# Gate/up stage of the FFN: software-pipelined operand forms, re-banked PSUM accumulators, and pinned issue order on all engines

A Trainium2 kernel in Tile, reviewed for correctness before it was run.

## The reference

~~~python
import math
import jax, jax.numpy as jnp
from jax import lax
import numpy as np
D_MODEL = 1024
BATCH = 1
SEQ = 1024
DEPTH = 1
MEM_LEN = 256
RET_HEADS = 8
RET_DK = 64
RET_DV = 64
RET_CHUNK = 128
RET_WIDTH = RET_HEADS * RET_DV
RET_THETA_BASE = 10000.0
DIFF_HEADS = 4
DIFF_DQK = 64
DIFF_DV = 2 * DIFF_DQK
DIFF_WIDTH = DIFF_HEADS * DIFF_DV
Q_BLOCK = 128
MIX_WIDTH = RET_WIDTH + DIFF_WIDTH
RET_QK_COLS = RET_HEADS * RET_DK
DIFF_QK_COLS = DIFF_HEADS * 2 * DIFF_DQK
IN_SIZES = (RET_QK_COLS, RET_QK_COLS, RET_WIDTH, RET_WIDTH, DIFF_QK_COLS, DIFF_QK_COLS, DIFF_WIDTH)
IN_COLS = 2 * RET_QK_COLS + 2 * RET_WIDTH + 2 * DIFF_QK_COLS + DIFF_WIDTH
XATTN_HEADS = 4
XATTN_DH = D_MODEL // XATTN_HEADS
FFN_HIDDEN = -(-(8 * D_MODEL) // (3 * 256)) * 256
EPS = 1e-6
kernel_name = "hymba_retention_diffattn_memxattn_swiglu"
def rms_norm(x, gain=None):
    xf = x.astype(jnp.float32)
    y = xf * lax.rsqrt(jnp.mean(xf * xf, axis=-1, keepdims=True) + EPS)
    if gain is not None:
        y = y * gain.astype(jnp.float32)
    return y.astype(x.dtype)
def rotary(x, pos):
    half = x.shape[-1] // 2
    inv = 1.0 / (RET_THETA_BASE ** jnp.linspace(0.0, 1.0, half, dtype=jnp.float32))
    ang = pos.astype(jnp.float32)[:, None] * inv[None, :]
    cos, sin = jnp.cos(ang), jnp.sin(ang)
    x1 = x[..., :half].astype(jnp.float32)
    x2 = x[..., half:].astype(jnp.float32)
    out = jnp.concatenate([x1 * cos - x2 * sin, x2 * cos + x1 * sin], axis=-1)
    return out.astype(x.dtype)
def retention_chunkwise(q, k, v):
    B, H, S, dk = q.shape
    dv = v.shape[-1]
    C = RET_CHUNK
    N = S // C
    log_g = jnp.log1p(-(2.0 ** (-5.0 - jnp.arange(H, dtype=jnp.float32))))
    idx = jnp.arange(C, dtype=jnp.float32)
    rel = idx[:, None] - idx[None, :]
    dmask = jnp.where(rel >= 0, jnp.exp(log_g[:, None, None] * jnp.maximum(rel, 0.0)), 0.0)
    zeta = jnp.exp(log_g[:, None] * (C - 1.0 - idx))
    xi = jnp.exp(log_g[:, None] * (idx + 1.0))
    g_chunk = jnp.exp(log_g * C)
    qc = q.reshape(B, H, N, C, dk)
    kc = k.reshape(B, H, N, C, dk)
    vc = v.reshape(B, H, N, C, dv)
    scores = jnp.einsum('bhncd,bhnjd->bhncj', qc, kc) * dmask[None, :, None]
    o_intra = jnp.einsum('bhncj,bhnjv->bhncv', scores, vc)
    kv = jnp.einsum('bhncd,bhncv->nbhdv', kc * zeta[None, :, None, :, None], vc).astype(jnp.float32)
    def step(R, kv_n):
        return R * g_chunk[None, :, None, None] + kv_n, R
    _, r_prev = lax.scan(step, jnp.zeros((B, H, dk, dv), jnp.float32), kv)
    o_inter = jnp.einsum('bhncd,nbhdv->bhncv', qc, r_prev) * xi[None, :, None, :, None]
    return (o_intra + o_inter).reshape(B, H, S, dv)
def diff_attention_causal(q, k, v, lam):
    B, H, _, S, dq = q.shape
    dv = v.shape[-1]
    nb = S // Q_BLOCK
    qb = q.reshape(B, H, 2, nb, Q_BLOCK, dq).transpose(3, 0, 1, 2, 4, 5)
    kpos = jnp.arange(S)
    scale = dq ** -0.5
    def block(args):
        q_blk, i = args
        qpos = i * Q_BLOCK + jnp.arange(Q_BLOCK)
        s = jnp.einsum('bhmqd,bhmkd->bhmqk', q_blk, k).astype(jnp.float32) * scale
        s = jnp.where(kpos[None, :] <= qpos[:, None], s, -jnp.inf)
        p = jax.nn.softmax(s, axis=-1)
        a = p[:, :, 0] - lam * p[:, :, 1]
        return jnp.einsum('bhqk,bhkd->bhqd', a.astype(v.dtype), v)
    o = lax.map(block, (qb, jnp.arange(nb)))
    return o.transpose(1, 2, 0, 3, 4).reshape(B, H, S, dv)
def setup_inputs(seed: int = 0) -> dict:
    key = jax.random.key(seed)
    ks = jax.random.split(key, 24)
    f32 = jnp.float32
    def w(k, shape, fan_in):
        return jax.random.normal(k, shape, f32) * (fan_in ** -0.5)
    def gain(k, shape):
        return 1.0 + 0.02 * jax.random.normal(k, shape, f32)
    L = DEPTH
    return {
        "x": jax.random.normal(ks[0], (BATCH, SEQ, D_MODEL), f32),
        "mem": jax.random.normal(ks[1], (BATCH, MEM_LEN, D_MODEL), f32),
        "norm_mix": gain(ks[2], (L, D_MODEL)),
        "w_in": w(ks[3], (L, D_MODEL, IN_COLS), D_MODEL),
        "diff_q_gain": gain(ks[4], (L, DIFF_DQK)),
        "diff_k_gain": gain(ks[5], (L, DIFF_DQK)),
        "diff_lambda": 0.1 * jax.random.normal(ks[6], (L, 4, DIFF_DQK), f32),
        "diff_subln": gain(ks[7], (L, DIFF_DV)),
        "group_scale": gain(ks[8], (L, MIX_WIDTH)),
        "w_out": w(ks[9], (L, MIX_WIDTH, D_MODEL), MIX_WIDTH),
        "norm_x": gain(ks[10], (L, D_MODEL)),
        "norm_mem": gain(ks[11], (L, D_MODEL)),
        "xq": w(ks[12], (L, D_MODEL, D_MODEL), D_MODEL),
        "xkv": w(ks[13], (L, D_MODEL, 2 * D_MODEL), D_MODEL),
        "xq_gain": gain(ks[14], (L, XATTN_DH)),
        "xk_gain": gain(ks[15], (L, XATTN_DH)),
        "xo": w(ks[16], (L, D_MODEL, D_MODEL), D_MODEL),
        "norm_ffn": gain(ks[17], (L, D_MODEL)),
        "w_gate": w(ks[18], (L, D_MODEL, FFN_HIDDEN), D_MODEL),
        "w_up": w(ks[19], (L, D_MODEL, FFN_HIDDEN), D_MODEL),
        "w_down": w(ks[20], (L, FFN_HIDDEN, D_MODEL), FFN_HIDDEN),
    }
def reference(x, mem, norm_mix, w_in, diff_q_gain, diff_k_gain, diff_lambda, diff_subln,
              group_scale, w_out, norm_x, norm_mem, xq, xkv, xq_gain, xk_gain, xo,
              norm_ffn, w_gate, w_up, w_down):
    B, S, D = x.shape
    M = mem.shape[1]
    pos = jnp.arange(S)
    split_at = list(np.cumsum(IN_SIZES)[:-1])
    for l in range(DEPTH):
        lam_init = 0.8 - 0.6 * math.exp(-0.3 * l)
        h = rms_norm(x, norm_mix[l])
        proj = h @ w_in[l]
        rq, rk, rv, rg, dq, dk, dv = jnp.split(proj, split_at, axis=-1)
        rq = rq.reshape(B, S, RET_HEADS, RET_DK).transpose(0, 2, 1, 3)
        rk = rk.reshape(B, S, RET_HEADS, RET_DK).transpose(0, 2, 1, 3)
        rv = rv.reshape(B, S, RET_HEADS, RET_DV).transpose(0, 2, 1, 3)
        rq = rotary(rq, pos)
        rk = rotary(rk, pos) * (RET_DK ** -0.5)
        o_ret = rms_norm(retention_chunkwise(rq, rk, rv).astype(x.dtype))
        o_ret = o_ret.transpose(0, 2, 1, 3).reshape(B, S, RET_WIDTH) * jax.nn.silu(rg)
        dq = dq.reshape(B, S, DIFF_HEADS, 2, DIFF_DQK).transpose(0, 2, 3, 1, 4)
        dk = dk.reshape(B, S, DIFF_HEADS, 2, DIFF_DQK).transpose(0, 2, 3, 1, 4)
        dv = dv.reshape(B, S, DIFF_HEADS, DIFF_DV).transpose(0, 2, 1, 3)
        dq = rms_norm(dq, diff_q_gain[l])
        dk = rms_norm(dk, diff_k_gain[l])
        lv = diff_lambda[l].astype(jnp.float32)
        lam = jnp.exp(jnp.sum(lv[0] * lv[1])) - jnp.exp(jnp.sum(lv[2] * lv[3])) + lam_init
        o_diff = diff_attention_causal(dq, dk, dv, lam)
        o_diff = rms_norm(o_diff, diff_subln[l]) * (1.0 - lam_init)
        o_diff = o_diff.transpose(0, 2, 1, 3).reshape(B, S, DIFF_WIDTH)
        mix = jnp.concatenate([o_ret, o_diff], axis=-1) * group_scale[l]
        x = x + mix @ w_out[l]
        h = rms_norm(x, norm_x[l])
        m = rms_norm(mem, norm_mem[l])
        q = (h @ xq[l]).reshape(B, S, XATTN_HEADS, XATTN_DH)
        k, v = jnp.split(m @ xkv[l], 2, axis=-1)
        k = k.reshape(B, M, XATTN_HEADS, XATTN_DH)
        v = v.reshape(B, M, XATTN_HEADS, XATTN_DH)
        q = rms_norm(q, xq_gain[l])
        k = rms_norm(k, xk_gain[l])
        s = jnp.einsum('bshd,bmhd->bhsm', q, k).astype(jnp.float32) * (XATTN_DH ** -0.5)
        p = jax.nn.softmax(s, axis=-1).astype(v.dtype)
        o = jnp.einsum('bhsm,bmhd->bshd', p, v).reshape(B, S, D)
        x = x + o @ xo[l]
        h = rms_norm(x, norm_ffn[l])
        x = x + (jax.nn.silu(h @ w_gate[l]) * (h @ w_up[l])) @ w_down[l]
    return x
_drawn_inputs = setup_inputs
def setup_inputs(seed=0):
    import zlib
    import numpy as np
    out = dict(_drawn_inputs(seed))
    spreads = {}
    factors = {'diff_q_gain': 6.183,
     'diff_k_gain': 5.316,
     'diff_subln': 5.216,
     'group_scale': 4.805,
     'norm_x': 8.0,
     'norm_mem': 8.0,
     'xq_gain': 8.0,
     'xk_gain': 8.0,
     'norm_ffn': 13.698}
    for name, (base, spread) in spreads.items():
        noise = np.random.default_rng([zlib.crc32(name.encode()), seed]).standard_normal(out[name].shape)
        drawn = base * np.exp(spread * noise) if base else spread * noise
        out[name] = __import__('jax').numpy.asarray(drawn.astype(out[name].dtype))
    for name, factor in factors.items():
        out[name] = (out[name] * factor).astype(out[name].dtype)
    return out
~~~

## The kernel before

This version passed the check below.

Parts that the change does not touch are left out, as marked.

~~~python
from contextlib import ExitStack
import numpy as np
import concourse.bacc as bacc
import concourse.bass as bass
import concourse.tile as tile
from concourse import bass_utils, mybir
F32 = mybir.dt.float32
F32R = mybir.dt.float32r
I32 = mybir.dt.int32
AF = mybir.ActivationFunctionType
ALU = mybir.AluOpType
AX = mybir.AxisListType
P = 128
S = 1024
D = 1024
NT = 8
KB = 8
M = 256
HID = 2816
NH = HID // P
EPS = 1e-6
MAGIC = 0x5F3759DF
NP = NH // 2
G_MIX, G_MEM, G_GS, G_SUB, G_DQ, G_DK, G_XQ, G_XK = 0, 8, 16, 24, 25, 26, 27, 29
NG = 31
U_RET, U_DIF, U_OUT, U_KV, U_XQ, U_XO, U_GU, U_DN = 0, 16, 28, 36, 52, 60, 68, 112
NU = 134
NW, NST, NT4, NH1, NH5, LEAD = 9, 3, 6, 12, 8, 4
AT_R = (0, 2, 3, 5)
AT_D = (0, 2, 3)
def body(ctx, tc, a, out):
    nc = tc.nc
    ve, sc, gp, sp = nc.vector, nc.scalar, nc.gpsimd, nc.sync
    class pe:
        @staticmethod
        def matmul(*args, **kw):
            return tc.keep_in_program_order(nc.tensor.matmul(*args, **kw))
        @staticmethod
        def transpose(*args, **kw):
            return tc.keep_in_program_order(nc.tensor.transpose(*args, **kw))
    cp = ctx.enter_context(tc.tile_pool(name="const", bufs=1))
    big = ctx.enter_context(tc.tile_pool(name="big", bufs=2))
    stp = ctx.enter_context(tc.tile_pool(name="stp", bufs=NST))
    up = ctx.enter_context(tc.tile_pool(name="up", bufs=NW))
    kvp = ctx.enter_context(tc.tile_pool(name="kvp", bufs=2))
    tp4 = ctx.enter_context(tc.tile_pool(name="tp4", bufs=NT4))
    sm = ctx.enter_context(tc.tile_pool(name="sm", bufs=2))
    drp = ctx.enter_context(tc.tile_pool(name="drp", bufs=1, space=bass.MemoryType.DRAM))
    ps_mm = ctx.enter_context(tc.tile_pool(name="ps_mm", bufs=2, space=bass.MemoryType.PSUM))
    ps_s = ctx.enter_context(tc.tile_pool(name="ps_s", bufs=2, space=bass.MemoryType.PSUM))
    ps_ms = ctx.enter_context(tc.tile_pool(name="ps_ms", bufs=2, space=bass.MemoryType.PSUM))
    def t4(name, dt=F32):
        return tp4.tile([P, 1024], dt, tag="t4", name=name)
    def kv8(name, dt=F32):
        return kvp.tile([P, 2, 1024], dt, tag="kv", name=name)
    def mm(name):
        return ps_mm.tile([P, 512], F32, tag="mm", name=name)
    def ms(name):
        return ps_ms.tile([P, 512], F32, tag="ms", name=name)
    def s2(name):
        return ps_s.tile([P, 1024], F32, tag="S", name=name)
    def small(n, tag, name):
        return sm.tile([P, n], F32, tag=tag, name=name)
    def bc(ap, n):
        return ap.unsqueeze(2).broadcast_to([ap.shape[0], ap.shape[1], n])
    def low(eng, dst, src, hi):
        eng.tensor_tensor(out=dst, in0=src, in1=hi.bitcast(F32), op=ALU.subtract)
    def raw(name):
        return stp.tile([P, 1024], F32, tag="st", name=name)
    ntp_ = [None]
    def unit(i, name, eng=None, pool=None, heng=None, stage=raw, pin=False):
        st = stage(f"st_{name}")
        sp.dma_start(st, a["w"][i])
        if pool is ntp_[0] and pool is not None:
            t = pool.tile([P, 2, 1024], F32R, tag="nt", name=f"u_{name}")
            hi, lo = t[:, 0], t[:, 1]
        else:
            hi, lo = ((pool or up).tile([P, 1024], F32R, tag="w", name=f"u{x}_{name}") for x in "hl")
        if heng is None:
            c = sc.copy(hi, st)
            if pin:
                tc.keep_in_program_order(c)
        else:
            heng.tensor_copy(hi, st)
        low(eng or gp, lo, st, hi)
        return hi, lo
    def mm3(ps, pairs, start=True, stop=True, **kw):
        n = len(pairs)
        for i, ((lh, ll), (rh, rl)) in enumerate(pairs):
            pe.matmul(ps, lh, rh, start=start and i == 0, stop=False, **kw)
            pe.matmul(ps, lh, rl, start=False, stop=False, **kw)
            pe.matmul(ps, ll, rh, start=False, stop=stop and i == n - 1, **kw)
    def mmf(ps, pairs):
        n = len(pairs)
        for i, (l, r) in enumerate(pairs):
            pe.matmul(ps, l, r, start=i == 0, stop=i == n - 1)
    def rsqrt(ss, n, mean, name):
        xh = small(32, "rs_x", f"rx_{name}")[:, :n]
        y = small(32, "rs_y", f"ry_{name}")[:, :n]
        w = small(32, "rs_w", f"rw_{name}")[:, :n]
        ve.tensor_scalar(out=xh, in0=ss, scalar1=-0.5 * mean, scalar2=-0.5 * EPS, op0=ALU.mult, op1=ALU.add)
        ve.tensor_scalar(out=ss, in0=ss, scalar1=mean, scalar2=EPS, op0=ALU.mult, op1=ALU.add)
        ve.tensor_scalar(out=y.bitcast(I32), in0=ss.bitcast(I32), scalar1=1, scalar2=None,
                         op0=ALU.logical_shift_right)
        ve.tensor_scalar(out=y.bitcast(I32), in0=y.bitcast(I32), scalar1=-1, scalar2=MAGIC,
                         op0=ALU.mult, op1=ALU.add)
        for it in range(3):
            if n == 1:
# ... lines 109 to 112 left out
            dst = ss if it == 2 else y
            ve.scalar_tensor_tensor(out=dst, in0=w, scalar=1.5, in1=y, op0=ALU.add, op1=ALU.mult)
    def halves(name):
        return [big.tile([P, KB, 2, 512], F32R, tag="A", name=f"{name}{h}") for h in range(2)]
# ... lines 117 to 121 left out
    c1 = p1.enter_context(tc.tile_pool(name="c1", bufs=1))
    h1p = p1.enter_context(tc.tile_pool(name="h1p", bufs=NH1))
    h5p = p1.enter_context(tc.tile_pool(name="h5p", bufs=NH5))
    uqp = p1.enter_context(tc.tile_pool(name="uqp", bufs=4))
    t4p = p1.enter_context(tc.tile_pool(name="t4p", bufs=3))
    def h1(name, dt=F32):
        return h1p.tile([P, 256], dt, tag="h1", name=name)
    def t4b(name):
        return t4p.tile([P, 1024], F32, tag="t4b", name=name)
    def h5(name):
        return h5p.tile([P, P], F32, tag="h5", name=name)
    def const(pool, name, shape, eng=sc):
        t = pool.tile(list(shape), F32, tag=name, name=name)
        eng.dma_start(t, a[name])
        return t
    gains = const(cp, "gains", (P, NG))
    lam_t = c1.tile([P, 384], F32, tag="lam", name="lam_t")
# ... lines 139 to 142 left out
    def load_part(kind, g, i):
        if kind == "r":
            return unit(U_RET + 4 * g + i, f"r{g}_{i}", eng=gp, pool=up if i else uqp, pin=True)
        return unit(U_DIF + 3 * g + i, f"d{g}_{i}", pool=uqp if i == 0 else up, pin=True)
    xst, xnt = {}, {}
    def load_xT(q, j, stage):
        st = stage(f"xs{q}_{j}")
        xst[q, j] = st.rearrange("p (k t) -> p k t", k=4)
        sp.dma_start(xst[q, j], a["xT"][:, 4 * j:4 * j + 4, 256 * q:256 * q + 256])
        if q:
            g = bc(gains[:, G_MIX + 4 * j:G_MIX + 4 * j + 4], 256)
            tc.keep_in_program_order(gp.tensor_tensor(out=xst[q, j], in0=xst[q, j], in1=g, op=ALU.mult))
    def load_x(t, stage):
        xnt[t] = stage(f"x_{t}")
        sp.dma_start(xnt[t], a["x"][t])
    def split_x(q, j):
        s3 = xst.pop((q, j))
        hv, o = xT[q // 2], 256 * (q % 2)
        if q:
            hi, lo = (hv[:, 4 * j:4 * j + 4, x, o:o + 256] for x in range(2))
            sc.copy(hi, s3)
            low(ve, lo, s3, hi)
            return
# ... lines 166 to 171 left out
    rstd = cp.tile([P, NT], F32, tag="rstd", name="rstd")
    rstd2 = cp.tile([P, NT], F32, tag="rstd2", name="rstd2")
    def token_norm(q):
        for t in (2 * q, 2 * q + 1):
            xt = xnt.pop(t)
            sc.activation(xt, xt, AF.Square, accum_out=rstd[:, t:t + 1])
        sl = rstd[:, 2 * q:2 * q + 2]
        with tc.high_priority():
            rsqrt(sl, 2, 1.0 / D, f"x{q}")
        ve.tensor_tensor(out=rstd2[:, 2 * q:2 * q + 2], in0=sl, in1=sl, op=ALU.mult)
    w0 = [unit(U_DIF, "d0_0", eng=ve, pool=uqp)]
    for j in range(2):
        load_xT(0, j, raw)
        split_x(0, j)
    w0 += [unit(U_DIF + i, f"d0_{i}", eng=ve, heng=ve, stage=t4) for i in (1, 2)]
    ones = const(cp, "ones", (P, 3))
    ident = const(cp, "ident", (P, P))
    tab = const(c1, "tab", (P, NT, 2, 32))
    causal = const(c1, "causal", (P, P))
    zeta = const(c1, "zeta", (P, 8))
    load_xT(1, 0, t4)
    load_xT(1, 1, t4)
    for t in range(2):
        load_x(t, t4)
    load_xT(2, 0, raw)
    load_xT(2, 1, raw)
    load_x(2, raw)
    load_x(3, t4)
    load_xT(3, 0, t4)
    load_xT(3, 1, t4)
    for t in range(4, 8):
        load_x(t, t4 if t < 7 else raw)
    gx = cp.tile([P, 11], F32, tag="gx", name="gx")
    ve.tensor_scalar(out=gx[:, 0:4], in0=gains[:, G_GS:G_GS + 4], scalar1=0.5, scalar2=None, op0=ALU.mult)
# ... lines 206 to 211 left out
    for i in range(2):
        r = c1.tile([P, P], F32, tag=f"R{i}", name=f"R{i}")
        gp.memset(r, 0.0)
        Rs.append(r)
    mix_d = drp.tile([KB, P, S], F32, tag="mix", name="mix_d")
    mixT = [None, None]
    def to_mix(om, kb, gain):
        mx = []
        def half(h, last):
            pt = ms(f"mt_{kb}_{h}")
            for t in range(4):
                pe.transpose(pt[:, t * P:t * P + P], om[:, (4 * h + t) * P:(4 * h + t + 1) * P], ident)
# ... lines 224 to 228 left out
            if h == 0:
                mx.append(t4(f"mx{kb}"))
            sc.activation(mx[0][:, 512 * h:512 * h + 512], pt, AF.Copy, scale=gain)
            if h == 1:
                sp.dma_start(mix_d[kb], mx[0])
        return [lambda last: half(0, last), lambda last: half(1, last)]
    log_g = np.log1p(-(2.0 ** (-5.0 - np.arange(8))))
    pend2, pend3 = [], []
    def cols(u, k, n, o=0, w=None):
        kk = 1024 // n
        b = n * (k % kk) + o
        w = n if w is None else w
        hi, lo = u[k // kk]
        return hi[:, b:b + w], lo[:, b:b + w]
    class Ret:
        def __init__(self, g, w):
            self.g, self.w = g, w
            self.msk = c1.tile([P, 2, P], F32, tag="msk", bufs=2, name=f"msk{g}")
            sp.dma_start(self.msk, a["msk"][:, g])
            self.xi = c1.tile([P, P], F32, tag="xi", bufs=2, name=f"xi{g}")
            sp.dma_start(self.xi, a["xi"][:, g])
            self.o, self.rg = t4b(f"ro{g}"), t4b(f"rg{g}")
            self.st = {}
        def gemm(self, t, i):
            if i == 0:
                self.ps = mm(f"g_r{self.g}_{t}")
            g, ps = self.g, self.ps
            mm3(ps, [(tok(xT, k, t), cols(self.w, k, 512)) for k in (2 * i, 2 * i + 1)], start=i == 0, stop=i == 3)
# ... lines 257 to 261 left out
            r32 = lambda ap: ap.rearrange("p (a b) -> p a b", b=32)
            src = r32(ps[:, 0:256])
            cosb = tab[:, t, 0:1, :].broadcast_to([P, 8, 32])
            sinb = tab[:, t, 1:2, :].broadcast_to([P, 8, 32])
            A, B, dst = r32(A), r32(B), r32(qk)
            ve.tensor_tensor(out=A, in0=src, in1=cosb, op=ALU.mult)
            ve.tensor_tensor(out=B, in0=src, in1=sinb, op=ALU.mult)
            gp.tensor_tensor(out=dst[:, 0::2, :], in0=A[:, 0::2, :], in1=B[:, 1::2, :], op=ALU.subtract)
            gp.tensor_tensor(out=dst[:, 1::2, :], in0=A[:, 1::2, :], in1=B[:, 0::2, :], op=ALU.add)
            sc.activation(v, ps[:, 256:384], AF.Copy, scale=rstd[:, t:t + 1])
            sc.activation(self.rg[:, t * P:t * P + P], ps[:, 384:512], AF.Copy, scale=rstd[:, t:t + 1])
# ... lines 273 to 275 left out
        def m1(self, n):
            qk, v = self.st[n]
            nm = f"{self.g}_{n}"
            tp = ms(f"rt{nm}")
            pe.transpose(tp[:, 0:128], qk[:, 0:128], ident)
            pe.transpose(tp[:, 128:256], qk[:, 128:256], ident)
            self.qT, self.kT = h5(f"rqT{nm}"), h5(f"rkT{nm}")
            ve.tensor_tensor(out=self.qT, in0=tp[:, 0:128], in1=self.xi, op=ALU.mult)
            sc.copy(self.kT, tp[:, 128:256])
            if n < NT - 1:
                self.kz = h5(f"rkz{nm}")
                gp.tensor_tensor(out=self.kz.rearrange("p (h d) -> p h d", h=2),
                                 in0=qk[:, 128:256].rearrange("p (h d) -> p h d", h=2),
                                 in1=bc(zeta[:, 2 * self.g:2 * self.g + 2], 64), op=ALU.mult)
# ... lines 290 to 327 left out
        def finish(self):
# ... lines 329 to 331 left out
            sqs = []
            def f0(last):
                sqs.append(t4(f"rsq{g}"))
                sc.activation(sqs[0], o, AF.Square)
# ... lines 336 to 345 left out
    class Diff:
        def __init__(self, g, w):
            self.g, self.w = g, w
            self.kT = kv8(f"dkT{g}", F32R)
            self.kv = kvp.tile([P, NT, 2 * P], F32, tag="kv", name=f"dkv{g}")
# ... lines 351 to 387 left out
        def e1(self, t):
# ... lines 389 to 394 left out
            ss = sm.tile([P, 4], F32, tag="dss", bufs=6, name=f"dsm{nm}")
# ... lines 396 to 415 left out
        def m1(self, i):
# ... lines 417 to 422 left out
            nmx, Z, rz, cf = (sm.tile([P, 2], F32, tag=x, bufs=3, name=f"{x}{nm}") for x in ("nmx", "Z", "rz", "cf"))
# ... lines 424 to 470 left out
        def finish(self):
            g, o = self.g, self.o
            ss = small(16, "ss16", f"doss{g}")[:, :8]
            def f0(last):
                sq = t4(f"dosq{g}")
                sc.activation(sq, o, AF.Square)
# ... lines 477 to 483 left out
    class Mem:
        def __init__(self):
# ... lines 486 to 496 left out
            self.rm = cp.tile([P, 2], F32, tag="rm", name="rm")
# ... lines 498 to 537 left out
    def item(n):
# ... lines 539 to 544 left out
        return objs[gi], n % NT
    def call(name, n):
        if 0 <= n < 64:
            o, t = item(n)
# ... lines 549 to 561 left out
    def load_mix(i):
# ... lines 563 to 567 left out
        for h in range(2):
            sl = slice(512 * h, 512 * h + 512)
            sc.copy(mixT[h][:, kb, 0, :], st[:, sl])
            low(ve, mixT[h][:, kb, 1, :], st[:, sl], mixT[h][:, kb, 0, :])
    def run_fin(last=False):
        if fins:
            fins.pop(0)(last)
# ... lines 575 to 595 left out
    neglam = cp.tile([P, 1], F32, tag="neglam", name="neglam")
# ... lines 597 to 604 left out
    for n in range(64):
# ... lines 606 to 619 left out
        if n == 0:
# ... lines 621 to 623 left out
            split_x(3, 1)
            call("e1", 3)
            token_norm(3)
            gp.tensor_tensor(out=tab.rearrange("p t a b -> p t (a b)"), in0=tab.rearrange("p t a b -> p t (a b)"),
                             in1=bc(rstd, 64), op=ALU.mult)
            ws[1] = [load_part(*order[1], i) for i in range(4)]
# ... lines 630 to 633 left out
        drain(pend3)
        call("e3", n + LEAD - 2)
    while len(fins) > 2:
        run_fin(True)
    for n in range(64 + LEAD, 72):
        gemm(n)
        if n > 65 + LEAD:
            run_fin(True)
    kn, vx = mem.kn, mem.vx
    p1.close()
    p2 = ExitStack()
    bp = p2.enter_context(tc.tile_pool(name="bp", bufs=1))
    xr2 = [bp.tile([P, 2, D], F32, tag="B", bufs=4, name=f"xr{t}") for t in range(4)]
    xr = [xr2[t // 2][:, t % 2] for t in range(NT)]
    xnp = p2.enter_context(tc.tile_pool(name="xnp", bufs=2))
    hfp = p2.enter_context(tc.tile_pool(name="hfp", bufs=2))
    ntp = ntp_[0] = p2.enter_context(tc.tile_pool(name="ntp", bufs=2))
    def add_res(t, c, ps):
        sl = xr[t][:, 512 * c:512 * c + 512]
        ve.tensor_tensor(out=sl, in0=ps, in1=sl, op=ALU.add)
    def xnp_tile(name):
        return xnp.tile([P, 1024], F32, tag="xn", name=name)
    def normed(t, grow, name, pool=None):
        r = small(1, "rn", f"r_{name}")
        xn = (pool or xnp_tile)(f"xn_{name}")
        sc.activation(xn, xr[t], AF.Square, accum_out=r)
        rsqrt(r, 1, 1.0 / D, name)
        ve.scalar_tensor_tensor(out=xn, in0=xr[t], scalar=r, in1=grow, op0=ALU.mult, op1=ALU.mult)
        return xn
    def to_hT(t, xn, pool=None):
        n = KB if pool is None else KB // 2
        hv, o = hT[t // 4], (t % 4) * P
        for k0 in range(0, KB, n):
            pt = (pool or s2)(f"tr_x{t}_{k0}")
            for k in range(n):
                pe.transpose(pt[:, k * P:k * P + P], xn[:, (k0 + k) * P:(k0 + k + 1) * P], ident)
            p3 = pt.rearrange("p (k t) -> p k t", t=P)
            ks = slice(k0, k0 + n)
            sc.copy(hv[:, ks, 0, o:o + P], p3)
            low(ve, hv[:, ks, 1, o:o + P], p3, hv[:, ks, 0, o:o + P])
    def gain_row(name):
        g = t4(name)
        sp.dma_start(g, a[name])
        return g
    grow = gain_row("g_x")
    hT = [None, None]
    mend = []
    def put(dst, name, t):
        if t % 4 == 0:
            dst[t // 4] = big.tile([P, KB, 2, 512], F32R, tag="A", name=f"{name}{t // 4}")
    for c in range(2):
        u = [unit(U_OUT + 4 * c + i, f"wo{c}_{i}", eng=ve if i % 2 else gp, pool=ntp if c and i < 2 else None)
             for i in range(4)]
        for t in range(NT):
            ps = mm(f"wo_{c}_{t}")
            mm3(ps, [(tok(mixT, k, t), cols(u, k, 512)) for k in kord])
            xt = t4(f"xres_{c}_{t}")[:, 0:512]
            sp.dma_start(xt, a["x"][t][:, 512 * c:512 * c + 512])
            ve.tensor_tensor(out=xr[t][:, 512 * c:512 * c + 512], in0=ps, in1=xt, op=ALU.add)
            if c == 0:
                continue
            put(hT, "hT", t)
            xn = normed(t, grow, f"x{t}", pool=t4 if t % 2 else None)
            mend.append(lambda pool=None, t=t, xn=xn: to_hT(t, xn, pool))
            if t in (3, 4, 5, 6):
                mend.pop(0)(ms)
    xns, bsrc, bt = [], {}, {}
    def b_sums(p):
        ev, od = xns
        xns.clear()
        eng = gp if p < 3 else ve
        T1, T2, T4 = (hfp.tile([P, 512], F32, tag=f"bs{i}", bufs=1, name=f"bs{p}_{i}") for i in (1, 2, 4))
        T3 = od[:, 0:512]
        for dst, l, r in ((T1, od[:, 0:512], ev[:, 0:512]), (T2, od[:, 512:1024], T1), (T4, ev[:, 512:1024], T2),
                          (T3, od[:, 512:1024], od[:, 0:512])):
            eng.tensor_tensor(out=dst, in0=l, in1=r, op=ALU.subtract)
        bsrc[p] = {1: ev[:, 0:512], 2: ev[:, 512:1024], 3: od[:, 512:1024], 5: T1, 6: T2, 7: T3, 4: T4}
    def b_tiles(f):
        if f in (1, 2, 3, 7):
            if "B" not in bt:
                bt["B"] = [big.tile([P, 4, 4, 512], F32R, tag="A", name=f"B{x}") for x in "lh"]
            return [t[:, (1, 2, 3, 7).index(f)] for t in bt["B"]]
        if f not in bt:
            pool, tag, n = {5: (kvp, "kv", None), 6: (ntp, "nt", None), 4: (bp, "B", 4)}[f]
            bt[f] = [pool.tile([P, 4, 512], F32R, tag=tag, bufs=n, name=f"B{f}{x}") for x in "lh"]
        return bt[f]
    def b_part(p, f, pool, eng=None):
        pt = pool(f"bt{p}_{f}")
        for k in range(4):
            pe.transpose(pt[:, k * P:k * P + P], bsrc[p][f][:, k * P:k * P + P], ident)
        p3 = pt.rearrange("p (k t) -> p k t", t=P)
        lo, hi = (x[:, :, P * p:P * p + P] for x in b_tiles(f))
        sc.copy(hi, p3)
        low(ve, lo, p3, hi)
    res_d = [drp.tile([P, D], F32, tag=f"res{t}", name=f"res_d{t}") for t in range(NT)]
    hd = {}
    def head(h):
        uq = [unit(U_XQ + 2 * h + i, f"xq{h}_{i}") for i in range(2)]
        uo = [unit(U_XO + 2 * h + i, f"xo{h}_{i}") for i in range(2)]
        vh = tp4.tile([P, 2, 2, 256], F32R, tag="t4", name=f"xv{h}")
        vsl = vx[:, :, 256 * h:256 * h + 256]
        sc.copy(vh[:, :, 0, :], vsl)
        low(gp, vh[:, :, 1, :], vsl, vh[:, :, 0, :])
        hd[h] = [uq, uo, vh, None]
    def head_k(h):
        kT = tp4.tile([P, 2, 2, 256], F32R, tag="t4", name=f"xkT{h}")
        tp = ms(f"xkt{h}")
        for i in range(2):
            for t in range(2):
# ... lines 743 to 752 left out
    def part2(name, src):
        t = tp4.tile([P, 2, 2, 256], F32R, tag="t4", name=name)
        sc.copy(t[:, :, 0, :], src)
        low(ve, t[:, :, 1, :], src, t[:, :, 0, :])
        return t
    st = {}
    def xG(n):
# ... lines 760 to 763 left out
        hv, o = hT[p // 2], 256 * (p % 2)
        ps = s2(f"xq{n}")[:, 0:512]
        for i in range(2):
            mm3(ps[:, 256 * i:256 * i + 256],
                [(cols(uq, k, 256, i * P, P), (hv[:, k, 0, o:o + 256], hv[:, k, 1, o:o + 256])) for k in range(KB)])
        sq = hfp.tile([P, 512], F32, tag="xsq", bufs=1, name=f"xsq{n}")
        qT = part2(f"xqT{n}", two(ps))
        sc.activation(sq, ps, AF.Square)
        ve.tensor_tensor(out=sq[:, 0:256], in0=sq[:, 0:256], in1=sq[:, 256:512], op=ALU.add)
        st[n] = [qT, sq]
    def xR(n):
        qT, sq = st[n]
        sp_ = ms(f"xss{n}")
        for e in range(2):
            pe.matmul(sp_[:, e:e + 1], sq[:, e * P:e * P + P], ones[:, 2:3], start=True, stop=True)
        rq = small(2, "rq", f"rq{n}")
        ve.tensor_copy(rq, sp_[:, 0:2])
        rsqrt(rq, 2, 1.0 / 256, f"q{n}")
        st[n] = [qT, rq]
    def xS(n):
        h, p = divmod(n, 4)
        qT, rq = st[n]
        kT = hd[h][3]
        s = s2(f"xs{n}")
        for e in range(2):
            mm3(s[:, 256 * e:256 * e + 256],
                [((qT[:, i, 0, e * P:e * P + P], qT[:, i, 1, e * P:e * P + P]), (kT[:, i, 0, :], kT[:, i, 1, :]))
                 for i in range(2)])
        nmx, Z = small(2, "xnm", f"xm{n}"), small(2, "xZ", f"xZ{n}")
        ve.tensor_reduce(out=nmx, in_=two(s[:, 0:512]), axis=AX.X, op=ALU.max, negate=True)
        ve.tensor_tensor(out=nmx, in0=nmx, in1=rq, op=ALU.mult)
        pr = hfp.tile([P, 512], F32, tag="xp", bufs=1, name=f"xp{n}")
# ... lines 796 to 801 left out
    def xT_(n):
        pr = st[n]
        tp = ms(f"xpt{n}")
        for mt in range(2):
            for e in range(2):
# ... lines 807 to 809 left out
    def xO(n):
        pT, vh = st[n], hd[n // 4][2]
        ot = ms(f"xot{n}")
        for i in range(2):
            mm3(ot[:, 256 * i:256 * i + 256],
                [((vh[:, mt, 0, i * P:i * P + P], vh[:, mt, 1, i * P:i * P + P]), (pT[:, mt, 0, :], pT[:, mt, 1, :]))
                 for mt in range(2)])
        st[n] = part2(f"xoT{n}", two(ot))
    def xX(n, parts=range(4), mm=mm):
        h, p = divmod(n, 4)
        oT, uo = st[n], hd[h][1]
        for e, c in [divmod(i, 2) for i in parts]:
            t = 2 * p + e
            ps = mm(f"xo{n}_{e}_{c}")
            mm3(ps, [((oT[:, i, 0, e * P:e * P + P], oT[:, i, 1, e * P:e * P + P]),
                      cols(uo[i:i + 1], 0, 1024, 512 * c, 512)) for i in range(2)])
            add_res(t, c, ps)
            if h == 3 and c == 1:
                sp.dma_start(res_d[t], xr[t])
                xns.append(normed(t, hd["g"], f"f{t}"))
                if e:
                    b_sums(p)
    mend.pop(0)(mm)
    xG(0)
    mend.pop(0)(mm)
    head_k(0)
    mend.pop(0)(mm)
    xR(0)
    for n in range(15):
        old = list(mend)
        mend.clear()
        xS(n)
        xG(n + 1)
        if n == 11:
            hd["g"] = gain_row("g_ffn")
        xT_(n)
        if n == 0:
            old[0](mm)
        else:
            for i in range(4):
                if i == 3:
                    xR(n + 1)
                xX(n - 1, (i,))
                if n == 14:
                    b_part(0, (1, 2, 3)[i] if i < 3 else 7, ms)
        if n % 4 == 3:
            head_k(n // 4 + 1)
        xO(n)
        if n == 0:
            xR(n + 1)
    xS(15)
    b_part(0, 5, ms)
    xX(14, (0, 1))
    b_part(0, 6, mm)
    b_part(0, 4, ms)
    xX(14, (2, 3))
    for i, f in enumerate((1, 2, 3)):
        b_part(1, f, (mm, ms)[i % 2])
    xT_(15)
    for i, f in enumerate((5, 6, 7, 4)):
        b_part(1, f, (mm, ms)[i % 2])
    def add(eng, dst, x, y):
        eng.tensor_tensor(out=dst, in0=x, in1=y, op=ALU.add)
    def sub(eng, dst, x, y):
        eng.tensor_tensor(out=dst, in0=x, in1=y, op=ALU.subtract)
    class Forms:
        def __init__(self, j):
            self.j, self.fs = j, {}
            if j:
                gu = bp.tile([P, 2, 1024], F32, tag="B", bufs=4, name=f"gu{j}")
                self.g, self.u = gu[:, 0], gu[:, 1]
                sp.dma_start(gu, a["w"][U_GU + 2 * j:U_GU + 2 * j + 2].rearrange("i p c -> p i c"))
            else:
                self.g, self.u = (raw(f"gu{j}_{i}") for i in range(2))
                for i, t in enumerate((self.g, self.u)):
                    sp.dma_start(t, a["w"][U_GU + 2 * j + i])
            self.form(1, self.g[:, 0:512], gp)
            self.form(2, self.g[:, 512:1024], gp)
        def form(self, f, src, eng):
            pool, tag = (xnp, "xn") if self.j and f in (3, 7) else (up, "w")
            self.fs[f] = t = pool.tile([P, 2, 512], F32R, tag=tag, name=f"f{f}_{self.j}")
            sc.copy(t[:, 0], src)
            low(eng, t[:, 1], src, t[:, 0])
        def sums(self):
            j, g, u = self.j, self.g, self.u
            A11, A12, A21, A22 = g[:, 0:512], g[:, 512:1024], u[:, 0:512], u[:, 512:1024]
            sa, sb = t4(f"sa{j}"), t4(f"sb{j}")
            S1, S2, S4, S3 = sa[:, 0:512], sa[:, 512:1024], sb[:, 0:512], sb[:, 512:1024]
            add(ve, S1, A21, A22)
            self.form(5, S1, gp)
            sub(ve, S2, S1, A11)
            self.form(6, S2, ve)
            sub(ve, S4, A12, S2)
            self.form(3, S4, gp)
            sub(ve, S3, A11, A21)
            self.form(7, S3, ve)
            self.form(4, A22, gp)
    wT = {}
    def w_forms(p):
        r = [raw(f"wd{p}_{i}") for i in range(2)]
        for i in range(2):
            sp.dma_start(r[i], a["w"][U_DN + 2 * p + i])
        B11, B12, B21, B22 = r[0][:, 0:512], r[0][:, 512:1024], r[1][:, 0:512], r[1][:, 512:1024]
        sub(ve, B11, B12, B11)
        sub(ve, B12, B22, B12)
        sub(ve, B22, B22, B11)
        sub(ve, B21, B21, B22)
        wT[p] = drp.tile([2, P, 1024], F32, tag=f"wT{p}", name=f"wT_d{p}")
        for i in range(2):
            sp.dma_start(wT[p][i], r[i])
    gF, Gs = {}, {}
    def g_forms(p):
        g1, g2 = Gs.pop(2 * p), Gs.pop(2 * p + 1)
        A11, A21, A12, A22 = g1[:, 0:512], g1[:, 512:1024], g2[:, 0:512], g2[:, 512:1024]
        x, y = t4(f"gSa{p}"), t4(f"gSb{p}")
        d = drp.tile([4, P, 1024], F32, tag=f"gF{p}", name=f"gF_d{p}")
        sp.dma_start(d[0][:, 0:512], A11)
        sp.dma_start(d[1], g2)
        add(ve, x[:, 0:512], A21, A22)
        sub(ve, x[:, 512:1024], x[:, 0:512], A11)
        sub(ve, y[:, 0:512], A11, A21)
        sub(ve, y[:, 512:1024], A12, x[:, 512:1024])
        sp.dma_start(d[2], x)
        sp.dma_start(d[3], y)
        gF[p] = d
    class GU:
        def __init__(self, j):
            self.j, self.forms = j, Forms(j)
            self.fs = self.forms.fs
            self.xz, self.y = s2(f"xz{j}"), mm(f"y{j}")
            self.G = self.U = None
        def prod(self, f, c=slice(0, 512)):
            z = f in (3, 5)
            ps = self.y[:, c] if f == 2 else self.xz[:, 512 * z + c.start:512 * z + c.stop]
            A, (bl, bh) = self.fs[f], b_tiles(f)
            mm3(ps, [((A[:, 0, P * kk:P * kk + P], A[:, 1, P * kk:P * kk + P]), (bh[:, kk, c], bl[:, kk, c]))
                     for kk in range(4)], start=f in (1, 2, 5), skip_group_check=f not in (1, 2, 5))
        def after(self, f, c=slice(0, 512)):
            X, Z = self.xz[:, c], self.xz[:, 512 + c.start:512 + c.stop]
            if self.G is None and f == 2:
                self.G = t4(f"G{self.j}")
            if self.U is None and f == 5:
                self.U = hfp.tile([P, 512], F32, tag="xsq" if self.j % 2 else "xp", bufs=1, name=f"U{self.j}")
            if f == 1 or f in (6,) or (f != 5 and self.G is None):
                return
            if f == 5:
                sc.copy(self.U[:, c], Z)
                return
            G1, G2 = self.G[:, c], self.G[:, 512 + c.start:512 + c.stop]
            U = self.U[:, c] if self.U is not None else None
            if f == 2:
                sc.copy(G1, self.y[:, c])
                add(ve, G1, X, G1)
                sc.activation(G1, G1, AF.Silu)
            if f == 3:
                sc.copy(G2, Z)
                add(ve, G2, X, G2)
                sc.activation(G2, G2, AF.Silu)
            if f == 7:
                add(ve, U, X, U)
                gp.tensor_tensor(out=G2, in0=G2, in1=U, op=ALU.mult)
            if f == 4:
                ve.tensor_tensor(out=G1, in0=X, in1=G1, op=ALU.mult)
                Gs[self.j] = self.G
                if self.j % 2 and c.stop == 512:
                    g_forms(self.j // 2)
        def go(self, f, c=slice(0, 512)):
            self.prod(f, c)
            self.after(f, c)
    c0, c1, call_ = slice(0, 256), slice(256, 512), slice(0, 512)
    o = GU(0)
    o.go(1, c0)
    xO(15)
    o.go(2, c0)
    for i, f in enumerate((1, 2, 3, 5)):
        b_part(2, f, (mm, ms)[i % 2])
    xX(15, (0, 1), ms)
    for i, f in enumerate((6, 7, 4)):
        b_part(2, f, (mm, ms)[i % 2])
    xX(15, (2, 3), ms)
    o.forms.sums()
    o.go(5, c0)
    o.prod(6, c0)
    o.go(3, c0)
    for i, f in enumerate((1, 2)):
        b_part(3, f, (mm, ms)[i % 2])
    o.go(7, c0)
    for i, f in enumerate((3, 5, 6, 7, 4)):
        if i == 2:
            o.go(4, c0)
        b_part(3, f, (ms, mm)[i % 2])
    for f in (1, 2, 5):
        o.go(f, c1)
    o.prod(6, c1)
    o.go(3, c1)
    for j in range(NH):
        n = GU(j + 1) if j + 1 < NH else None
        if n:
            n.forms.sums()
            n.go(1)
        o.go(7, c1 if j == 0 else call_)
        if n:
            n.go(2)
        o.go(4, c1 if j == 0 else call_)
        if j % 2 == 0:
            w_forms(j // 2)
        if n:
            n.go(5)
            n.prod(6)
            n.go(3)
        o = n
    res = [bp.tile([P, 2, D], F32, tag="B", bufs=4, name=f"res{t}") for t in range(4)]
    res = [res[t // 2][:, t % 2] for t in range(NT)]
    for t in range(NT):
        sp.dma_start(res[t], res_d[t])
    xs_ = [s2(f"dx{i}") for i in range(2)]
    X = [xs_[i // 2][:, 512 * (i % 2):512 * (i % 2) + 512] for i in range(4)]
    Y = [(mm, ms)[i // 2](f"dy{i}") for i in range(4)]
    gsrc = {1: (0, 0), 2: (1, 0), 4: (1, 1), 5: (2, 0), 6: (2, 1), 7: (3, 0), 3: (3, 1)}
    wsrc = {5: (0, 0), 7: (0, 1), 4: (1, 0), 6: (1, 1)}
    outs = {1: [(X, 0, 0)], 2: [(Y, 0, 0, 1)], 6: [(X, 0, 1)], 5: [(Y, 1, 1)], 7: [(X, 1, 1, 1)],
            3: [(Y, 0, 1, 1)], 4: [(X, 1, 0, 1)]}
    h5_ = lambda i: slice(512 * i, 512 * i + 512)
    for f in (1, 2, 6, 5, 7, 3, 4):
        bank = Y if f in (2, 5, 3) else X
        for p in range(NP):
            s_ = raw(f"ds{f}_{p}")
            d, x = gsrc[f]
            sp.dma_start(s_[:, 0:512], gF[p][d][:, h5_(x)])
            if f in wsrc:
                d, x = wsrc[f]
                sp.dma_start(s_[:, 512:1024], wT[p][d][:, h5_(x)])
            else:
                sp.dma_start(s_[:, 512:1024], a["w"][U_DN + 2 * p + (f > 1)][:, h5_(f == 3)])
            hi, lo = (up.tile([P, 1024], F32R, tag="w", name=f"d{x}{f}_{p}") for x in "hl")
            sc.copy(hi, s_)
            low(ve, lo, s_, hi)
            for i in range(4):
                sl = slice(P * i, P * i + P)
                mm3(bank[i], [((hi[:, sl], lo[:, sl]), (hi[:, 512:1024], lo[:, 512:1024]))],
                    start=p == 0 and f in (1, 2, 5), stop=p == NP - 1, skip_group_check=f not in (1, 2, 5))
        for b_, e, c, *last in outs[f]:
            for i in range(4):
                t = 2 * i + e
                dst = res[t][:, h5_(c)]
                add(ve, dst, b_[i], dst)
                if last:
                    sp.dma_start(out[t][:, h5_(c)], dst)
    p2.close()
def consts():
    f = np.float32
    half = 32
    inv = f(1.0) / (f(10000.0) ** np.linspace(0.0, 1.0, half, dtype=f))
    ang = np.arange(S, dtype=f)[:, None] * inv.astype(f)[None, :]
    tab = np.stack([np.cos(ang.astype(np.float64)), np.sin(ang.astype(np.float64))], axis=1)
    tab = tab.reshape(NT, P, 2, half).transpose(1, 0, 2, 3)
    log_g = np.log1p(-(2.0 ** (-5.0 - np.arange(8))))
# ... lines 1067 to 1076 left out
def layout(x, mem, norm_mix, w_in, diff_q_gain, diff_k_gain, diff_lambda, diff_subln, group_scale, w_out,
# ... lines 1078 to 1103 left out
    u.append(xo[0].reshape(KB, P, D))
    for j in range(NH):
        for m in (w_gate[0], w_up[0]):
            u.append(units(m[:, j * P:j * P + P]))
    u.append(w_down[0].reshape(NH, P, D))
    r["w"] = np.concatenate(u)
    assert r["w"].shape == (NU, P, 1024)
# ... lines 1111 to 1118 left out
def build(arrays):
    nc = bacc.Bacc("TRN2", target_bir_lowering=False, num_devices=1, dynamic_dma_scratch_size=1024)
    aps = {k: nc.dram_tensor(f"in_{k}_dram", v.shape, mybir.dt.from_np(v.dtype), kind="ExternalInput").ap()
           for k, v in arrays.items()}
    out = nc.dram_tensor("out_0_dram", (NT, P, D), F32, kind="ExternalOutput").ap()
# ... lines 1124 to 1127 left out
def kernel(**inputs):
    arrays = layout(**{k: np.asarray(v) for k, v in inputs.items()})
    nc = build(arrays)
    if not nc.is_finalized():
        nc.finalize()
    feed = {f"in_{k}_dram": v for k, v in arrays.items()}
# ... lines 1134 to 1136 left out
~~~

## The change

The gate/up loop is rewritten so that each trip interleaves the products of two hidden blocks with the preparation of the next operand forms, one form at a time, in a hand-chosen order. A wrapper around the vector, scalar, GpSimd and sync engines keeps that order while `pin[0]` is set. The X and Z accumulators become separate PSUM tiles, weight loads are issued a block earlier, and the sums S1/S2 and S4/S3 live in a `t4` tile and an `xn` tile, so all seven forms can share the `up` pool. The aim is to keep TensorE fed without the scheduler reordering the supporting work.

~~~diff
--- before.py
+++ after.py
@@ -29,9 +29,19 @@
 AT_R = (0, 2, 3, 5)
 AT_D = (0, 2, 3)
 def body(ctx, tc, a, out):
     nc = tc.nc
-    ve, sc, gp, sp = nc.vector, nc.scalar, nc.gpsimd, nc.sync
+    pin = [False]
+    class Engine:
+        def __init__(self, eng):
+            self.eng = eng
+        def __getattr__(self, name):
+            f = getattr(self.eng, name)
+            def call(*args, **kw):
+                r = f(*args, **kw)
+                return tc.keep_in_program_order(r) if pin[0] else r
+            return call
+    ve, sc, gp, sp = (Engine(e) for e in (nc.vector, nc.scalar, nc.gpsimd, nc.sync))
     class pe:
         @staticmethod
         def matmul(*args, **kw):
             return tc.keep_in_program_order(nc.tensor.matmul(*args, **kw))
@@ -873,43 +883,47 @@
     def sub(eng, dst, x, y):
         eng.tensor_tensor(out=dst, in0=x, in1=y, op=ALU.subtract)
     class Forms:
         def __init__(self, j):
-            self.j, self.fs = j, {}
+            self.j, self.fs, self.s = j, {}, {}
             if j:
                 gu = bp.tile([P, 2, 1024], F32, tag="B", bufs=4, name=f"gu{j}")
                 self.g, self.u = gu[:, 0], gu[:, 1]
                 sp.dma_start(gu, a["w"][U_GU + 2 * j:U_GU + 2 * j + 2].rearrange("i p c -> p i c"))
             else:
                 self.g, self.u = (raw(f"gu{j}_{i}") for i in range(2))
                 for i, t in enumerate((self.g, self.u)):
                     sp.dma_start(t, a["w"][U_GU + 2 * j + i])
-            self.form(1, self.g[:, 0:512], gp)
-            self.form(2, self.g[:, 512:1024], gp)
-        def form(self, f, src, eng):
-            pool, tag = (xnp, "xn") if self.j and f in (3, 7) else (up, "w")
-            self.fs[f] = t = pool.tile([P, 2, 512], F32R, tag=tag, name=f"f{f}_{self.j}")
+        def form(self, f, eng=None):
+            g, u, s = self.g, self.u, self.s
+            A11, A12, A21, A22 = g[:, 0:512], g[:, 512:1024], u[:, 0:512], u[:, 512:1024]
+            eng = eng or ve
+            if f in (5, 3):
+                s["a" if f == 5 else "b"] = (t4 if f == 5 else xnp_tile)(f"s{f}_{self.j}")
+            if f == 5:
+                src = s["a"][:, 0:512]
+                add(ve, src, A21, A22)
+            elif f == 6:
+                src = s["a"][:, 512:1024]
+                sub(ve, src, s["a"][:, 0:512], A11)
+            elif f == 3:
+                src = s["b"][:, 0:512]
+                sub(ve, src, A12, s["a"][:, 512:1024])
+            elif f == 7:
+                src = s["b"][:, 512:1024]
+                sub(ve, src, A11, A21)
+            else:
+                src = {1: A11, 2: A12, 4: A22}[f]
+            self.fs[f] = t = up.tile([P, 2, 512], F32R, tag="w", name=f"f{f}_{self.j}")
             sc.copy(t[:, 0], src)
             low(eng, t[:, 1], src, t[:, 0])
-        def sums(self):
-            j, g, u = self.j, self.g, self.u
-            A11, A12, A21, A22 = g[:, 0:512], g[:, 512:1024], u[:, 0:512], u[:, 512:1024]
-            sa, sb = t4(f"sa{j}"), t4(f"sb{j}")
-            S1, S2, S4, S3 = sa[:, 0:512], sa[:, 512:1024], sb[:, 0:512], sb[:, 512:1024]
-            add(ve, S1, A21, A22)
-            self.form(5, S1, gp)
-            sub(ve, S2, S1, A11)
-            self.form(6, S2, ve)
-            sub(ve, S4, A12, S2)
-            self.form(3, S4, gp)
-            sub(ve, S3, A11, A21)
-            self.form(7, S3, ve)
-            self.form(4, A22, gp)
-    wT = {}
+    wd, wT = {}, {}
+    def w_load(p):
+        wd[p] = [raw(f"wd{p}_{i}") for i in range(2)]
+        for i in range(2):
+            sp.dma_start(wd[p][i], a["w"][U_DN + 2 * p + i])
     def w_forms(p):
-        r = [raw(f"wd{p}_{i}") for i in range(2)]
-        for i in range(2):
-            sp.dma_start(r[i], a["w"][U_DN + 2 * p + i])
+        r = wd.pop(p)
         B11, B12, B21, B22 = r[0][:, 0:512], r[0][:, 512:1024], r[1][:, 0:512], r[1][:, 512:1024]
         sub(ve, B11, B12, B11)
         sub(ve, B12, B22, B12)
         sub(ve, B22, B22, B11)
@@ -932,53 +946,49 @@
         sp.dma_start(d[2], x)
         sp.dma_start(d[3], y)
         gF[p] = d
     class GU:
-        def __init__(self, j):
-            self.j, self.forms = j, Forms(j)
-            self.fs = self.forms.fs
-            self.xz, self.y = s2(f"xz{j}"), mm(f"y{j}")
+        def __init__(self, j, forms):
+            self.j, self.forms, self.fs = j, forms, forms.fs
+            self.x = (ms(f"x{j}") if j else s2(f"x{j}"))[:, 0:512]
+            self.z, self.y = s2(f"z{j}")[:, 0:512], mm(f"y{j}")
             self.G = self.U = None
         def prod(self, f, c=slice(0, 512)):
-            z = f in (3, 5)
-            ps = self.y[:, c] if f == 2 else self.xz[:, 512 * z + c.start:512 * z + c.stop]
+            ps = (self.y if f == 2 else self.z if f in (3, 5) else self.x)[:, c]
             A, (bl, bh) = self.fs[f], b_tiles(f)
             mm3(ps, [((A[:, 0, P * kk:P * kk + P], A[:, 1, P * kk:P * kk + P]), (bh[:, kk, c], bl[:, kk, c]))
                      for kk in range(4)], start=f in (1, 2, 5), skip_group_check=f not in (1, 2, 5))
         def after(self, f, c=slice(0, 512)):
-            X, Z = self.xz[:, c], self.xz[:, 512 + c.start:512 + c.stop]
-            if self.G is None and f == 2:
+            X, Z = self.x[:, c], self.z[:, c]
+            if f == 2 and self.G is None:
                 self.G = t4(f"G{self.j}")
-            if self.U is None and f == 5:
+            if f == 5 and self.U is None:
                 self.U = hfp.tile([P, 512], F32, tag="xsq" if self.j % 2 else "xp", bufs=1, name=f"U{self.j}")
-            if f == 1 or f in (6,) or (f != 5 and self.G is None):
-                return
             if f == 5:
                 sc.copy(self.U[:, c], Z)
                 return
             G1, G2 = self.G[:, c], self.G[:, 512 + c.start:512 + c.stop]
-            U = self.U[:, c] if self.U is not None else None
-            if f == 2:
-                sc.copy(G1, self.y[:, c])
-                add(ve, G1, X, G1)
-                sc.activation(G1, G1, AF.Silu)
-            if f == 3:
-                sc.copy(G2, Z)
-                add(ve, G2, X, G2)
-                sc.activation(G2, G2, AF.Silu)
+            if f in (2, 3):
+                g = G1 if f == 2 else G2
+                sc.copy(g, self.y[:, c] if f == 2 else Z)
+                add(ve, g, X, g)
+                sc.activation(g, g, AF.Silu)
             if f == 7:
+                U = self.U[:, c]
                 add(ve, U, X, U)
                 gp.tensor_tensor(out=G2, in0=G2, in1=U, op=ALU.mult)
             if f == 4:
                 ve.tensor_tensor(out=G1, in0=X, in1=G1, op=ALU.mult)
                 Gs[self.j] = self.G
-                if self.j % 2 and c.stop == 512:
-                    g_forms(self.j // 2)
         def go(self, f, c=slice(0, 512)):
             self.prod(f, c)
-            self.after(f, c)
+            if f not in (1, 6):
+                self.after(f, c)
     c0, c1, call_ = slice(0, 256), slice(256, 512), slice(0, 512)
-    o = GU(0)
+    f0 = Forms(0)
+    f0.form(1, gp)
+    f0.form(2, gp)
+    o = GU(0, f0)
     o.go(1, c0)
     xO(15)
     o.go(2, c0)
     for i, f in enumerate((1, 2, 3, 5)):
@@ -986,9 +996,10 @@
     xX(15, (0, 1), ms)
     for i, f in enumerate((6, 7, 4)):
         b_part(2, f, (mm, ms)[i % 2])
     xX(15, (2, 3), ms)
-    o.forms.sums()
+    for f, eng in ((5, gp), (6, ve), (3, gp), (7, ve), (4, gp)):
+        f0.form(f, eng)
     o.go(5, c0)
     o.prod(6, c0)
     o.go(3, c0)
     for i, f in enumerate((1, 2)):
@@ -997,28 +1008,56 @@
     for i, f in enumerate((3, 5, 6, 7, 4)):
         if i == 2:
             o.go(4, c0)
         b_part(3, f, (ms, mm)[i % 2])
+    fn = Forms(1)
     for f in (1, 2, 5):
         o.go(f, c1)
+    fn.form(1)
+    fn.form(2)
     o.prod(6, c1)
     o.go(3, c1)
+    pin[0] = True
     for j in range(NH):
-        n = GU(j + 1) if j + 1 < NH else None
+        n, c = None, c1 if j == 0 else call_
+        if j % 2 == 0:
+            w_load(j // 2)
+        if j + 1 < NH:
+            n = GU(j + 1, fn)
+            fm = Forms(j + 2) if j + 2 < NH else None
+            n.prod(1)
+            fn.form(5)
+        o.prod(7, c)
         if n:
-            n.forms.sums()
-            n.go(1)
-        o.go(7, c1 if j == 0 else call_)
+            fn.form(6)
+            fn.form(3)
+        o.after(7, c)
         if n:
-            n.go(2)
-        o.go(4, c1 if j == 0 else call_)
+            n.prod(2)
+            fn.form(7)
+            n.after(2)
+        o.prod(4, c)
+        if n and fm:
+            fm.form(1)
+        o.after(4, c)
+        if n:
+            n.prod(5)
+            if fm:
+                fm.form(2)
+            n.after(5)
+            n.prod(6)
+            fn.form(4)
         if j % 2 == 0:
             w_forms(j // 2)
         if n:
-            n.go(5)
-            n.prod(6)
-            n.go(3)
+            n.prod(3)
+        if j % 2:
+            g_forms(j // 2)
+        if n:
+            n.after(3)
+            fn = fm
         o = n
+    pin[0] = False
     res = [bp.tile([P, 2, D], F32, tag="B", bufs=4, name=f"res{t}") for t in range(4)]
     res = [res[t // 2][:, t % 2] for t in range(NT)]
     for t in range(NT):
         sp.dma_start(res[t], res_d[t])
~~~

## The check

The check is the build for the chip, then a run in the instruction-level simulator with its race detector on. The run must end, and the outputs must be finite and agree with the reference within bounds. The ways it can end:

A. it passes
B. a data race: two accesses to the same memory (SBUF, PSUM or DRAM) that nothing orders, a PSUM bank conflict among them
C. a semaphore race: a wait that different increments can meet, or an increment or clear that is not ordered with a wait and can change what the wait sees
D. deadlock or hang: instructions wait on each other for ever, whether the build finds the cycle, the simulator stops, or the run times out
E. NaN or inf turns up in an output or on the way
F. wrong values: finite, but they differ from the reference by more than the check allows
G. a read of memory that was never written or still holds another tile's data, or an access out of bounds
H. the build refuses the kernel: no space, an operand or instruction that the hardware rules do not allow, or a check of the builder such as low-precision accumulation
I. the chip stops the program with an error

## The review, before the run

The largest risk is slots: several tiles changed pool, and all PE work is kept in program order by the `pe` class.

**The `xn` pool (2 slots), before the loop.**
- `form` now does `(t4 if f == 5 else xnp_tile)(f"s{f}_{self.j}")`, so S4/S3 of every block, block 0 included, takes an `xn` slot. The old code put `sb` in `t4`, and it used `xnp` for forms only under `if self.j and f in (3, 7)`, never for block 0.
- At that point `xX(15, ...)` has just called `normed(t, hd["g"], f"f{t}")` for t = 6 and 7. Both results are `xn` tiles. `b_sums(3)` keeps them as `bsrc[3]`: forms 1 and 2 are halves of `ev` (`xn_f6`), forms 3 and 7 are halves of `od` (`xn_f7`). Both slots are therefore held.
- `xn_f6` is released only after the transposes of `b_part(3, 1)` and `b_part(3, 2)`. `xn_f7` is released only after `b_part(3, 3)` and `b_part(3, 7)`.
- In code order `f0.form(3, gp)` comes after those writes and before any `b_part(3, ...)`. It is a third `xn` tile for two slots.
- The PE order is `o.go(5, c0)`, `o.prod(6, c0)`, `o.go(3, c0)`, then `b_part(3, 1)` and `b_part(3, 2)`. `prod(3)` reads `self.fs[3]`, which is copied from `s["b"][:, 0:512]`, the tile `s3_0`.
- The cycle is: `s3_0` waits for an `xn` slot. The slot waits for the `b_part(3, 1)` and `b_part(3, 2)` transposes. Those wait behind the `prod(3, c0)` matmuls in PE order. The matmuls wait for `f3_0`, which waits for `s3_0`.
- Nothing can break it. Every matmul and transpose goes through `keep_in_program_order`, and tiles of one tag take slots in the order written. `pin[0]` is still False here, so the new wrapper is not involved. The build should report the slot deadlock.

**The rest, supposing that place were passed.**
- `ms`: `x_{j+1}` starts at `n.prod(1)` while `x_j` is live; `x_{j-1}` ended at the previous `o.after(4, c)`. Two slots suffice.
- `s2`: block 0 holds both slots (`x0`, `z0`). `z1` is first written at `n.prod(5)`, after `z0`'s last read. Later trips hold at most one.
- `mm`: `y_{j+1}` starts after `y_j` was read in `after(2)`.
- Accumulation: X starts at form 1 and adds 6, 7, 4. Z starts at 5 and adds 3. Separate banks keep the start flags apart. The c1 start in block 0 comes after c0 is finished.
- `up` (9): seven block-0 forms plus `f1_1`, `f2_1` fit. Inside a trip the peak, counted in code order, is about five.
- `t4` (6): at `g_forms` three G tiles plus x and y make five; the S1/S2 tile has already been released.
- `B` (4): B4 low/high hold two. `gu_{j+2}` reuses `gu_j`, whose last reader was `fn.form(4)` one trip earlier.
- `st` (3): `w_load` takes two, freed by `w_forms` in the same trip.
- `xn` inside the loop: one S4/S3 tile per trip, so two slots suffice there. Only block 0 is wrong.
- Pinned order: each loop tile's slot is freed by earlier code, so pinning adds no cycle.
- Loop ends: at j = 20 `fm` is None and guarded. At j = 21 `n` is None, and `g_forms(10)` still runs.
- Numerics: S1 = A21+A22, S2 = S1−A11, S4 = A12−S2 and S3 = A11−A21 are unchanged. DRAM spill layouts are unchanged.
- The `Engine` wrapper returns the instruction, as earlier uses of `keep_in_program_order` do.

The least trustworthy place is the `xnp_tile` choice in `form` when `f0.form(3, gp)` runs.

Chances: A 4%, B 1%, C 1%, D 90%, E 0.5%, F 1%, G 1%, H 1%, I 0.5%.

Forecast: D.

## The result

The version deadlocked.

~~~text
DeadlockException: Deadlock detected!
Tile wd0_1_10884 (needed by I-10886, InstDMACopy from kernel.py::40) is waiting for a slot of tag 'st' of pool 'stp' (bufs=3); all of that tag's slots are held by gu0_0_10489, gu0_1_10490, wd0_0_10883.
Tile s3_0_10679 (needed by I-10680, InstTensorTensor from kernel.py::40) is waiting for a slot of tag 'xn' of pool 'xnp' (bufs=2); all of that tag's slots are held by xn_f6_10592, xn_f7_10647.
If the tiles on a line above must be live at the same time, raise bufs= for their tag or give some of them another tag.
  line 1169, in kernel: nc = build(arrays)
  line 1163, in build: with tile.TileContext(nc) as tc:
~~~

## The repair

A later version passed the same check. Against the failing version:

~~~diff
--- before.py
+++ after.py
@@ -892,19 +892,19 @@
             else:
                 self.g, self.u = (raw(f"gu{j}_{i}") for i in range(2))
                 for i, t in enumerate((self.g, self.u)):
                     sp.dma_start(t, a["w"][U_GU + 2 * j + i])
         def form(self, f, eng=None):
             g, u, s = self.g, self.u, self.s
             A11, A12, A21, A22 = g[:, 0:512], g[:, 512:1024], u[:, 0:512], u[:, 512:1024]
             eng = eng or ve
             if f in (5, 3):
-                s["a" if f == 5 else "b"] = (t4 if f == 5 else xnp_tile)(f"s{f}_{self.j}")
+                s["a" if f == 5 else "b"] = (t4 if f == 5 or self.j == 0 else xnp_tile)(f"s{f}_{self.j}")
             if f == 5:
                 src = s["a"][:, 0:512]
                 add(ve, src, A21, A22)
             elif f == 6:
                 src = s["a"][:, 512:1024]
                 sub(ve, src, s["a"][:, 0:512], A11)
             elif f == 3:
                 src = s["b"][:, 0:512]
                 sub(ve, src, A12, s["a"][:, 512:1024])
~~~

## Why

The fault is the pool chosen in `form`: `(t4 if f == 5 else xnp_tile)(f"s{f}_{self.j}")`. For form 3 it takes an `xn` slot in every block, block 0 included. The earlier code drew both sum tiles from `t4`. It sent forms to `xnp` only under `if self.j and f in (3, 7)`, so block 0 never used that pool there.

`xnp` has `bufs=2`. In code order:

1. `xX(15, (0, 1), ms)` calls `normed` for t = 6 and writes `xn_f6`.
2. `xX(15, (2, 3), ms)` does the same for t = 7 and writes `xn_f7`. `b_sums(3)` then stores views of both in `bsrc[3]`: forms 1 and 2 are halves of `xn_f6`, forms 3 and 7 halves of `xn_f7`.
3. The loop `for f, eng in ((5, gp), (6, ve), (3, gp), (7, ve), (4, gp))` reaches `f0.form(3, gp)`, where the first write of `s3_0` needs a third slot.
4. `o.go(5, c0)`, `o.prod(6, c0)` and `o.go(3, c0)` come next on TensorE.
5. Only after them come `b_part(3, 1)` and `b_part(3, 2)`, whose transposes are the last readers of `xn_f6`. The last readers of `xn_f7`, `b_part(3, 3)` and `b_part(3, 7)`, come later still.

The holders `xn_f6` and `xn_f7` therefore stand before the waiter `s3_0`, and the reads that would free them stand after it. The matmuls of `prod(3, c0)` need `f3_0`, which is copied from `s3_0`. Every matmul and transpose goes through `keep_in_program_order`, so the transposes of `b_part(3, ...)` cannot pass those matmuls, and the circle closes. The message names the slot wait in it: `s3_0_10679` waits for tag `xn`, held by `xn_f6_10592` and `xn_f7_10647`.

The `st` line of the message follows from this. `gu0_0` and `gu0_1` took their slots first. Their remaining readers include the subtractions that write S4 and S3 into `s3_0`, and these are stuck. Later in code order, `w_load(0)` asks for two `raw` tiles. `wd0_0` took the third slot, and `wd0_1` waits for one of the `gu0` tiles. Nothing that `s3_0` needs depends on `wd0_1`, so this wait is no part of the circle.

The repair is one line: `t4 if f == 5 or self.j == 0 else xnp_tile`. Block 0's S4/S3 tile goes back to `t4`, where the earlier version kept it, so form 3 no longer waits for the `xn` slots. The matmuls can run, the transposes follow, and both `xn` slots come free. The `gu0` tiles also come free, which clears the `st` wait without any change to `stp`. This removes the circle itself and does not hide it; the later version passed the whole check.

The `Engine` wrapper, `pin`, `w_load`, the separate X and Z tiles and the new loop order are unchanged by the repair. `pin[0]` is still False when `f0.form(3, gp)` is traced.

The message does not print the chain through TensorE; that link is read from the code. Nothing shown settles whether issuing the `b_part(3, ...)` calls before `o.go(3, c0)`, or giving `xnp` a third buffer, would also build. Both are not run.

## On a chip

The kernel never reaches a chip, because the exception is raised while it is being built. The circle is a real one and no quirk of the checker: a program with these waits could not finish, and the Trainium skill's page "Debugging Trainium Hangs" lists an unsatisfiable set of dependencies among the causes of a kernel hang. That it would hang on a chip follows from the code and that page; not run.

## The review in hindsight

The review named the fault and chose D. The step that decided it was listing the tiles alive in `xnp` when `f0.form(3, gp)` is reached. It traced `xX(15, ...)` through `normed` and `b_sums(3)` to `bsrc[3]`, and counted "a third `xn` tile for two slots". It then placed the last reads of the holders after `o.go(3, c0)` in TensorE order, which turned a short wait into a circle.

It also set the old guard `if self.j and f in (3, 7)` against the new expression, which showed that block 0 had been exempt before.

It did not foresee the `st` line of the message, the wait of `wd0_1`. Its `st` entry says "`w_load` takes two, freed by `w_forms` in the same trip" and does not count the two `gu0` tiles. That entry was written on the supposition that the `xn` place had been passed, and the repaired version passed with `stp` unchanged, so its conclusion stands. Counting `gu0_0` and `gu0_1` would have shown that the `st` tag stalls as a consequence.

## What to carry to other kernels

When a change moves a tile to another pool or drops a condition such as `if self.j`, count the tiles of that tag alive at the new first write, for the first trip separately from the steady loop. For each holder, find its last reader and ask whether that reader stands, on an engine kept in program order, behind work that needs the waiter; if that holds for every holder, the wait never ends. When a deadlock message lists several waits, look for the one that closes on itself: here moving one tile cleared both.
